# A change to a kernel

A Trainium2 kernel in Tile. Each change is traced through the code before it is run; then its result is given, and at the end why.

## The inputs

From the reference program:

~~~python
D_MODEL = 2048
BATCH = 1
SEQ = 512
DEPTH = 2
CHUNK = 64
N_META = 16
D_A = D_MODEL // 2
CONV_WIDTH = 31
H_B = 8
DH_B = D_MODEL // (2 * H_B)
D_C = D_MODEL // 8
H_IDX = 16
D_IDX = 64
TOPK_MAX = 256
Q_BLOCK = 128
N_BUCKETS = 32
MAX_DISTANCE = 128
D_MIX_EVEN = D_A + H_B * DH_B
EVEN_SPLITS = (D_A, D_A, D_A, H_B * DH_B, D_C, H_B * DH_B, H_IDX * D_IDX, D_IDX, H_IDX)
P_EVEN = sum(EVEN_SPLITS)
H_C = 16
DK_C = D_MODEL // H_C
DV_C = D_MODEL // H_C
D_REC = H_C * DK_C
N_EVEN = (DEPTH + 1) // 2
N_ODD = DEPTH // 2
RMS_EPS = 1e-6
LN_EPS = 1e-5
NEG_INF = -1e30
kernel_name = 'chunk_causal_hybrid_conv_dsa_hgrn2'
_drawn_inputs = setup_inputs
def setup_inputs(seed: int = 0) -> dict:
    key = jax.random.key(seed)
    ks = jax.random.split(key, 20)
    nrm = lambda k, shape, s: jax.random.normal(k, shape, jnp.float32) * s
    return {
        'x': nrm(ks[0], (BATCH, SEQ, D_MODEL), 1.0),
        'meta_tokens': nrm(ks[1], (N_META, D_MODEL), 1.0),
        'norm_gain': 1.0 + nrm(ks[2], (DEPTH, D_MODEL), 0.02),
        'final_norm_gain': 1.0 + nrm(ks[3], (D_MODEL,), 0.02),
        'rel_bias_table': nrm(ks[4], (N_BUCKETS, H_B), 0.5),
        'w_in_even': nrm(ks[5], (N_EVEN, D_MODEL, P_EVEN), D_MODEL ** -0.5),
        'conv_w': nrm(ks[6], (N_EVEN, CONV_WIDTH, D_A), CONV_WIDTH ** -0.5),
        'conv_b': nrm(ks[7], (N_EVEN, D_A), 0.01),
        'conv_ln_gain': 1.0 + nrm(ks[8], (N_EVEN, D_A), 0.02),
        'conv_ln_bias': nrm(ks[9], (N_EVEN, D_A), 0.01),
        'kv_norm_gain': 1.0 + nrm(ks[10], (N_EVEN, D_C), 0.02),
        'w_uk': nrm(ks[11], (N_EVEN, H_B, D_C, DH_B), D_C ** -0.5),
        'w_uv': nrm(ks[12], (N_EVEN, H_B, D_C, DH_B), D_C ** -0.5),
        'w_out_even': nrm(ks[13], (N_EVEN, D_MIX_EVEN, D_MODEL), D_MIX_EVEN ** -0.5),
        'w_in_odd': nrm(ks[14], (N_ODD, D_MODEL, 4 * D_REC), D_MODEL ** -0.5),
        'lb_logits': nrm(ks[15], (DEPTH, D_REC), 0.1),
        'rec_norm_gain': 1.0 + nrm(ks[16], (N_ODD, D_REC), 0.02),
        'w_out_odd': nrm(ks[17], (N_ODD, D_REC, D_MODEL), D_REC ** -0.5),
    }
def setup_inputs(seed=0):
    import zlib
    import numpy as np
    out = dict(_drawn_inputs(seed))
    spreads = {}
    factors = {'norm_gain': 2.893,
     'final_norm_gain': 8.64,
     'conv_b': 8.0,
     'conv_ln_gain': 31.73,
     'conv_ln_bias': 58.231,
     'kv_norm_gain': 8.0,
     'lb_logits': 8.0,
     'rec_norm_gain': 25.773}
    for name, (base, spread) in spreads.items():
        noise = np.random.default_rng([zlib.crc32(name.encode()), seed]).standard_normal(out[name].shape)
        drawn = base * np.exp(spread * noise) if base else spread * noise
        out[name] = __import__('jax').numpy.asarray(drawn.astype(out[name].dtype))
    for name, factor in factors.items():
        out[name] = (out[name] * factor).astype(out[name].dtype)
    return out
~~~

## The kernel

This version passes the check below. Parts that the changes do not touch are left out, as marked.

~~~python
import math
from contextlib import ExitStack
import numpy as np
import concourse.bass as bass
import concourse.bass_isa as bass_isa
import concourse.tile as tile
from concourse import mybir
from concourse._compat import with_exitstack
F32 = mybir.dt.float32
F32R = mybir.dt.float32r
F16 = mybir.dt.float16
U8 = mybir.dt.uint8
I32 = mybir.dt.int32
BF16 = mybir.dt.bfloat16
AF = mybir.ActivationFunctionType
OP = mybir.AluOpType
AX = mybir.AxisListType.X
SEQ = 512
NM = 16
T = SEQ + NM
HT = T // 2
D = 2048
KT = D // 128
HB = 8
NB = 4
TOPK = 128
CW = 31
NEG = -1e30
TAKEN = -3e38
BIG = 3e38
EPS = 1e-6
LN_EPS = 1e-5
BL = 1056
BOFF = 527
LEVELS = (1, 2, 4, 8, 16, 32, 64)
KS, QS = 2.0 ** 14, 1.0
# ... lines 37 to 43 stand in the diff
         + [([128, T], "mb", 2)] * 2)
V_G0, V_G1, V_GF = 0, 16, 32
V_CW = 48
V_CB = V_CW + 8 * CW
V_LG = V_CB + 8
V_LB = V_LG + 8
V_KV = V_LB + 8
V_LL0 = V_KV + 2
V_LL1 = V_LL0 + 16
V_RG = V_LL1 + 16
NV = V_RG + 16
S_KW, S_QI, S_C, S_GLU, S_GQ, S_GA = 0, 3, 1, 11, 27, 43
S_OE = 51
S_FQV = 67
S_G = S_FQV + 48
# ... lines 59 to 61 left out
def trunk_kernel(ctx: ExitStack, tc: tile.TileContext, x: bass.AP, w: bass.AP, wukv: bass.AP,
                 vecs: bass.AP, relt: bass.AP, onehot: bass.AP, ident_in: bass.AP,
                 lmask: bass.AP, out: bass.AP, tap=None):
    nc = tc.nc
    V, S, G, P, Q = nc.vector, nc.scalar, nc.gpsimd, nc.tensor, nc.sync
    def band(level):
        return tc.high_priority(level * 1000000)
    WGT, EVAC, SIDE, CONV = 5, 4, 3, 2
    consts = ctx.enter_context(tc.tile_pool(name="consts", bufs=1, side="left"))
    wpool = ctx.enter_context(tc.tile_pool(name="wpool", bufs=3, side="left"))
    main_ps = ctx.enter_context(tc.tile_pool(name="main_ps", bufs=3, space=bass.MemoryType.PSUM))
    side_ps = ctx.enter_context(tc.tile_pool(name="side_ps", bufs=3, space=bass.MemoryType.PSUM))
    dram = ctx.enter_context(tc.tile_pool(name="dram", bufs=1, space=bass.MemoryType.DRAM))
    def cst(shape, dt, name):
        return consts.tile(shape, dt, name=name, bufs=1)
    def ps1():
        return side_ps.tile([128, 512], F32, name="s1", bufs=4)
# ... lines 79 to 97 left out
    S.activation(ones_h, ones_c, AF.Copy, scale=2.0)
# ... lines 99 to 112 left out
    EXP = float(2 ** 23)
    queued = {}
    def all_sum(out, src, op=None):
        queued["G"] = G.partition_all_reduce(out, src, channels=128, reduce_op=op or bass_isa.ReduceOp.add)
    def half_exponent(u, total):
        V.tensor_scalar(u, total.bitcast(I32), 24, 23, op0=OP.logical_shift_right, op1=OP.logical_shift_left)
    def scale_from(total, name, pool=consts):
        u = pool.tile([128, 1], I32, name=name + "u", bufs=1)
        half_exponent(u, total)
        sc = pool.tile([128, 1], I32, name=name + "s", bufs=1)
        V.tensor_scalar(sc, u, -1.0, 204 * EXP, op0=OP.mult, op1=OP.add)
        back = pool.tile([128, 1], F32, name=name + "b", bufs=1)
        V.tensor_scalar(back, u, 1.0, -27 * EXP, op0=OP.mult, op1=OP.add)
        return sc.bitcast(F32), back
    vmax = cst([128, 8], F32, "vmax")
    vabs = cst([128, 8], F32, "vabs")
    with band(WGT + 1):
        for i, (at, n) in enumerate(((V_G0, 16), (V_G1, 16), (V_LG, 8), (V_LB, 8), (V_KV, 2), (V_RG, 16))):
# ... lines 131 to 133 left out
        V.tensor_tensor(vmax, vmax, vmax, op=OP.mult)
# ... lines 135 to 137 left out
        gains = cst([128, 2, 16], F32, "gains")
        for i, at in enumerate((V_G0, V_G1)):
            V.tensor_scalar(gains[:, i, :], vec[:, at:at + 16], xscale[i][0], None, op0=OP.mult)
    stat = cst([128, 3, 16], F32, "stat")
# ... lines 142 to 146 left out
        w32 = wpool.tile([128, 2048], F32, name="w32", bufs=3)
# ... lines 148 to 151 left out
    def square_sum(src, ss):
        junk = wpool.tile([128, 2048], BF16, name="junk", bufs=1)
        S.activation(junk[:, :src.shape[-1]], src, AF.Square, accum_out=ss)
    def scales(total, back):
        u = wpool.tile([128, 1], I32, name="u", bufs=4)
        half_exponent(u, total)
        sc = wpool.tile([128, 1], I32, name="sc", bufs=4)
        V.tensor_scalar(sc, u, -1.0, 204 * EXP, op0=OP.mult, op1=OP.add)
        inv = wpool.tile([128, 1], I32, name="inv", bufs=4)
        V.tensor_scalar(inv, u, back, None, op0=OP.add)
        return sc.bitcast(F32), inv.bitcast(F32)
    def split_weights(src, sc):
        hi = wpool.tile([128, 1024], F16, name="wh", bufs=5)
        lo = wpool.tile([128, 1024], F16, name="wl", bufs=5)
        queued["S"] = S.activation(hi, src, AF.Identity, scale=sc)
        V.scalar_tensor_tensor(lo, src, sc, hi, op0=OP.mult, op1=OP.subtract)
        return hi, lo
    def behind(name):
        return tc.issue_after(queued[name].ins) if name in queued else ExitStack()
    def load(s, back, keep=None, known=None):
        w32 = load_raw(s)
        if known is None:
            ss = wpool.tile([128, 1], F32, name="ss", bufs=4)
# ... lines 175 to 178 left out
            known = scales(total, back)
        sc, inv = known
        halves = [split_weights(w32[:, 1024 * n:1024 * (n + 1)], sc) for n in range(2)]
        return [h[0] for h in halves], [h[1] for h in halves], inv
    def bank():
# ... lines 184 to 186 left out
    def stripe(s, X, back, wide=True, order=(0, 1), ring=None, keep=None, known=None):
        cols = columns(wide)
        ring = [r or bank for r in ring or (None, None)]
        parts = [(r(), sl) for r, sl in zip(ring, cols)]
        parts = [(p[:, :sl.stop - sl.start], sl) for p, sl in parts]
        with band(WGT):
            hi, lo, inv = load(s, back, keep, known)
        for n, half in enumerate(order):
            for o, sl in parts:
                for k in range(8):
                    kt = half * 8 + k
                    xh, xl = X[kt]
                    ws = slice(k * 128, k * 128 + 128)
                    if xh.shape[-1] == SEQ:
                        sl = slice(0, SEQ)
                    P.matmul(o, hi[half][:, ws], xh[:, sl], start=n == 0 and k == 0, stop=False)
                    P.matmul(o, hi[half][:, ws], xl[:, sl], start=False, stop=False)
                    P.matmul(o, lo[half][:, ws], xh[:, sl], start=False, stop=n == 1 and k == 7)
        return parts, inv
    def raw_stripes(X, gain, todo):
        jobs = []
        for w32, m, ring in todo:
            ring = [r or bank for r in ring]
            parts = [(r(), sl) for r, sl in zip(ring, columns(True))]
# ... lines 211 to 224 left out
        for p, sl in parts:
# ... lines 226 to 228 left out
        for p, sl in parts:
            V.tensor_tensor(dst[:, sl.start - o:sl.stop - o], p[:dst.shape[0]], rstd[:dst.shape[0], sl],
                            op=OP.mult)
    def split_rounded(pool, src):
        xh = pool.tile([128, T], F32R, name="ch", bufs=2)
        xl = pool.tile([128, T], F32R, name="cl", bufs=2)
        S.activation(xh, src, AF.Identity)
        V.tensor_tensor(xl, src, xh.bitcast(F32), op=OP.subtract)
        return xh, xl
    def split(pair, src, scale):
        xh, xl = pair[:, 0, :], pair[:, 1, :]
        S.activation(xh, src, AF.Identity, scale=scale)
        V.scalar_tensor_tensor(xl, src, scale, xh, op0=OP.mult, op1=OP.subtract)
        return xh, xl
    def mean_bcast(ones, src, tmp, n=T, ring=(None, None)):
        pieces = []
        step = HT if n == T else n
        for o in range(0, n, step):
            p = (ring[len(pieces)] or ps1)()
            for j, s in enumerate(src):
                P.matmul(p[:, :step], ones, s[:, o:o + step], start=j == 0, stop=j == len(src) - 1)
            pieces.append((p[:, :step], slice(o, o + step)))
        return pieces
    def rstd_from(pieces, dst, eps, tmp=None):
        for p, sl in pieces:
            S.activation(dst[:, sl], p, AF.Ln, bias=eps)
            done = S.activation(dst[:, sl], dst[:, sl], AF.Exp, scale=-0.5)
            if tmp is not None:
                t = tmp[:, sl]
                S.activation(t, dst[:, sl], AF.Square)
                V.scalar_tensor_tensor(t, p, eps, t, op0=OP.add, op1=OP.mult)
                S.activation(t, t, AF.Identity, scale=-0.5, bias=c15)
                V.tensor_tensor(dst[:, sl], dst[:, sl], t, op=OP.mult)
        return done
    bdram = dram.tile([HB, 16, BL], F32, name="bdram")
# ... lines 264 to 290 stand in the diff
    with band(WGT + 1):
        for k in range(KT):
            shape, name, bufs = STAGE[k]
            hin = et(shape, F32, name, bufs)
            if len(shape) > 2:
                hin = hin.rearrange("p a b -> p (a b)")
            hin = hin[:, :T]
            Q.dma_start(hin, x[k])
            if k == 0:
                wkw = load_raw(S_KW, 2)
            if k in (3, 10):
                wc.append(load_raw(S_C + k // 10))
            xin.append(hin)
    sums = []
    with band(EVAC):
        for k in range(KT):
            if k in {0:("acc",2),6:("acc",2),11:("L",3)}:
                acc0 = et([128, T], F32, *{0:("acc",2),6:("acc",2),11:("L",3)}[k])
                sums.append(acc0)
                S.activation(acc0, xin[k], AF.Square)
            else:
                sq = et([128, T], F32, "sq", 3)
                S.activation(sq, xin[k], AF.Square)
                V.tensor_tensor(acc0, acc0, sq, op=OP.add)
    rstd0 = et([128, T], F32, "rstd", 1)
    with band(EVAC):
        queued["S"] = rstd_from(mean_bcast(ones_d, sums, None, ring=(pso, ps1)), rstd0, eps_r)
    with band(WGT):
# ... lines 319 to 325 stand in the diff
                       ap=[[BL - 8, nq // 8], [-1, 8], [1, ns]])
    def wk(t):
        return NM + 128 * (t + 1)
    kw = et([128, T], F32, "qh", 2)
    ps, cps = raw_stripes(xin, V_G0, [(wkw, 80, (None, None)), (wc[0], 128, (ps1, ps1))])
    cps = [cps] + raw_stripes(xin, V_G0, [(wc[1], 128, (None, ps1))])
    with band(EVAC):
        evac(kw[:80], ps, rstd0)
    wiT = et([128, NB, NM], F32, "wiT", 1)
    with band(SIDE):
        p = ps1()
        with behind("P"):
          for t in range(NB):
            P.transpose(p[:, t * NM:(t + 1) * NM], kw[64:80, NM + 128 * t:NM + 128 * (t + 1)],
                        ident[64:80, 64:80])
        V.tensor_scalar(wiT.rearrange("p a b -> p (a b)"), p[:, :NB * NM], 1.0 / 32, None, op0=OP.mult)
        ki = et([128, T], F32, "gt", 3)
        G.dma_start(ki[:64], kw[:64])
        G.dma_start(ki[64:], kw[:64])
        kih = epools["ei"].tile([128, T], F32R, name="kih", bufs=1)
        kil = epools["ei"].tile([128, T], F32R, name="kil", bufs=1)
        S.activation(kih, ki, AF.Identity)
        V.tensor_tensor(kil[:64], ki[:64], kih[:64].bitcast(F32), op=OP.subtract)
        V.tensor_tensor(kil[64:], ki[64:], ki[64:], op=OP.subtract)
    back0 = xscale[0][1]
    half0 = cst([128, 1], F32, "half0")
# ... lines 352 to 354 left out
    for j in range(2):
# ... lines 356 to 358 left out
        with band(SIDE):
            sq = et([128, T], F32, "sq", 3)
# ... lines 361 to 363 left out
    with band(SIDE):
# ... lines 365 to 369 left out
        rt = et([32, HB], F32, "rt", 1)
# ... lines 371 to 387 left out
    def keys_values(pr):
        with band(WGT):
            w32 = wpool.tile([128, 2048], F32, name="w32", bufs=3)[:, :1024]
            Q.dma_start(w32, wukv[pr])
            hi = E.tile([128, 1024], F32R, name="uh", bufs=1)
            lo = E.tile([128, 1024], F32R, name="ul", bufs=1)
            S.activation(hi, w32, AF.Copy)
            V.tensor_tensor(lo, w32, hi.bitcast(F32), op=OP.subtract)
            ss = wpool.tile([128, 1], F32, name="ss", bufs=4)
# ... lines 397 to 399 left out
        for hh in range(2):
            Kh = et([128, T], F32, "Kh", 3)
            for half in range(2):
# ... lines 403 to 405 left out
                for k in range(2):
                    ws = slice((2 * hh + k) * 128, (2 * hh + k + 1) * 128)
                    for a, b in ((hi, 0), (hi, 1), (lo, 0)):
                        P.matmul(p[:, :HT], a[:, ws], CX[k][b][:, sl], start=n == 0, stop=n == 5)
                        n += 1
                S.activation(Kh[:, sl], p[:, :HT], AF.Copy, scale=128.0 ** -0.5)
            Ks.append(Kh)
        Vs = [et([128, 5, 128], F32, "Vt", 3) for _ in range(2)]
        for Vh in Vs:
            G.memset(Vh[:, 0, :], 0.0)
        for i, (s0, ns) in enumerate(blocks):
            p = ps1()
            n = 0
            for k in range(2):
                ws = slice(512 + k * 256, 512 + (k + 1) * 256)
                for a, b in ((hi, 0), (hi, 1), (lo, 0)):
                    P.matmul(p[:ns, :256], CX[k][b][:, s0:s0 + ns], a[:, ws], start=n == 0, stop=n == 5)
                    n += 1
            for hh in range(2):
                S.activation(Vs[hh][:ns, i, :], p[:ns, hh * 128:(hh + 1) * 128], AF.Copy)
        return Ks, Vs
    M = []
    for t in range(NB):
        m = et([128, wk(t)], F32, f"mask{t}", 1)
        with band(SIDE):
            G.memset(m, 0.0)
            G.memset(m[:64, wk(t) - 64:], NEG)
        M.append(m)
    def scores(j):
# ... lines 435 to 441 stand in the diff
                S.activation(hi[hf], ps[0][0][hf], AF.Identity, scale=inv[hf])
                V.scalar_tensor_tensor(lw[hf], ps[0][0][hf], inv[hf], hi[hf].bitcast(F32),
                                       op0=OP.mult, op1=OP.subtract)
                G.dma_start(q[other], ql[hf])
        with band(SIDE):
            for t in range(NB):
                for hh in range(2):
                    h, W = 2 * j + hh, wk(t)
                    q = (qa, qb)[hh]
                    qs = slice(128 * t, 128 * (t + 1))
                    for s0, s1 in (((0, W),) if W <= 512 else ((0, HT), (HT, W))):
                        p = ps1()
                        se = max(s1, s0 + 256)
                        P.matmul(p[:, :se - s0], q[:, qs], kih[:, s0:se], start=True, stop=False)
                        P.matmul(p[:, :se - s0], q[:, qs], kil[:, s0:se], start=False, stop=True)
                        r = et([128, T], F32, "sq", 3)
                        S.activation(r[:, :s1 - s0], p[:, :s1 - s0], AF.Relu)
                        V.scalar_tensor_tensor(M[t][:, s0:s1], r[:, :s1 - s0], wiT[:, t, h:h + 1],
                                               M[t][:, s0:s1], op0=OP.mult, op1=OP.add)
    def select(t):
        with band(SIDE):
            for _ in range(TOPK // 8):
                m8 = et([128, 8], F32, "m8", 2)
                V.max(m8, M[t])
                V.match_replace(M[t], m8, M[t], TAKEN)
# ... lines 467 to 469 left out
    def glu(i):
        ps, inv = stripe(S_GLU + 2 * i, X0, half0)
        g = et([128, T], F32, "gt", 3)
        with band(EVAC):
            for p, sl in ps:
                S.activation(g[:, sl], p, AF.Tanh, scale=inv)
        ps, inv = stripe(S_GLU + 2 * i + 1, X0, back0)
        v = et([128, T], F32, "gt", 3)
        u = et([128, CW - 1 + T], F32, "u", 2)
        with band(EVAC):
            put(v, ps, inv)
            V.memset(u[:, :CW - 1], 0.0)
            V.scalar_tensor_tensor(u[:, CW - 1:], g, 1.0, v, op0=OP.add, op1=OP.mult)
        z = et([128, T], F32, "z", 8)
        eng = V
        with band(CONV):
            eng.tensor_scalar(z, u[:, :T], col(V_CW + i * CW), col(V_CB + i), op0=OP.mult, op1=OP.add)
            for j in range(1, CW):
# ... lines 488 to 495 stand in the diff
            S.activation(dst, a, AF.Tanh, scale=0.5)
            V.scalar_tensor_tensor(dst, dst, 1.0, a, op0=OP.add, op1=OP.mult)
    MB = []
    def attend(h, qh, gb, Kh, Vt):
        o = pso()
        def softmax(t, nq, q0, W):
            e = et([128, T], F32, "L", 3)
            G.dma_start(e[:nq, :W], bias_rows(h, q0, nq, 0, W))
            if t is not None:
                G.dma_start(e[:, :W], M[t], accum_op=OP.add)
            L = e
            st = et([128, 4], F32, "st", 3)
            parts = ((0, W),) if W <= 512 else ((0, HT), (HT, W))
            for i, (s0, s1) in enumerate(parts):
                p = ps1()
                P.matmul(p[:nq, :s1 - s0], qh[:, q0:q0 + nq], Kh[:, s0:s1], start=True, stop=True)
                V.tensor_tensor_reduce(L[:nq, s0:s1], p[:nq, :s1 - s0], e[:nq, s0:s1], -1.0,
                                       st[:nq, i - 1:i] if i else BIG, OP.add, OP.min,
                                       st[:nq, i:i + 1])
            i = len(parts) - 1
            S.activation(L[:nq, :W], L[:nq, :W], AF.Exp, bias=st[:nq, i:i + 1], scale=-1.0,
                         accum_out=st[:nq, 2:3])
            V.reciprocal(st[:nq, 3:4], st[:nq, 2:3])
            S.activation(L[:nq, :W], L[:nq, :W], AF.Identity, scale=st[:nq, 3:4])
            return L
        for t in range(NB):
            q0, W = NM + 128 * t, wk(t)
            L = softmax(t, 128, q0, W)
            pt = et([128, 5, 128], F32, "pt", 2)
# ... lines 525 to 531 left out
            for j in range(t + 2):
                P.matmul(o[:, 128 * t:128 * (t + 1)], Vt[:, j, :], pt[:, j, :],
                         start=j == 0, stop=j == t + 1)
        mb = et([128, T], F32, "mb", 2)
        V.tensor_tensor(mb[:, NM:], o, gb[:, NM:], op=OP.mult)
        L = softmax(None, NM, 0, NM)
        p = ps1()
        P.transpose(p[:NM, :NM], L[:NM, :NM], ident[:NM, :NM])
        pt = et([128, 5, 128], F32, "pt", 2)
        V.tensor_copy(pt[:NM, 0, :NM], p[:NM, :NM])
        p = ps1()
        P.matmul(p[:, :NM], Vt[:NM, 0, :], pt[:NM, 0, :NM], start=True, stop=True)
        V.tensor_tensor(mb[:, :NM], p[:, :NM], gb[:, :NM], op=OP.mult)
        if h < 6:
            Q.dma_start(mbd[h], mb)
        else:
            MB.append(mb)
    def head(h):
        if h % 2 == 0:
            with band(SIDE):
                kv.append(keys_values(h // 2))
        gb = et([128, T], F32, "gb", 2)
        gate(S_GQ + 2 * h, gb, stat[:, 1, h:h + 1])
        ps, inv = stripe(S_GQ + 2 * h + 1, X0, back0)
        qh = et([128, T], F32, "qh", 2)
        with band(EVAC):
            put(qh, ps, inv)
# ... lines 559 to 564 stand in the diff
            V.tensor_tensor(zs, Z[0], Z[1], op=OP.add)
            for i in range(2, 8):
                V.tensor_tensor(zs, zs, Z[i], op=OP.add)
            mu = et([128, T], F32, "acc", 2)
            for p, sl in mean_bcast(ones_a, [zs], None):
                S.activation(mu[:, sl], p, AF.Copy)
            vs_ = et([128, T], F32, "acc", 2)
            for i in range(8):
                V.tensor_tensor(Z[i], Z[i], mu, op=OP.subtract)
                if i == 0:
                    S.activation(vs_, Z[i], AF.Square)
                else:
                    sq = et([128, T], F32, "sq", 3)
                    S.activation(sq, Z[i], AF.Square)
                    V.tensor_tensor(vs_, vs_, sq, op=OP.add)
# ... lines 580 to 595 stand in the diff
            S.activation(z, z, AF.Identity, scale=col(V_LG + i), bias=col(V_LB + i))
            th = et([128, T], F32, "gt", 3)
            S.activation(th, z, AF.Tanh, scale=0.5)
# ... lines 599 to 635 stand in the diff
    rstd1 = r2p.tile([128, T], F32, name="rstd1", bufs=1)
    acc1 = U.tile([128, T], F32, name="acc1", bufs=1)
    back1 = xscale[1][1]
    gss = r2p.tile([128, 16, 2], F32, name="gss", bufs=1)
    gstat = r2p.tile([128, 16], F32, name="gstat", bufs=1)
    oss = r2p.tile([128, 16, 2], F32, name="oss", bufs=1)
    raws = []
    def early_load(s):
        for o in (0, 1024):
            raw = ht([128, 1024], F32, "gw", 2)
            S.dma_start(raw, w[s, :, o:o + 1024])
            raws.append(raw)
    H1 = []
    HIN = []
    def residual0():
# ... lines 651 to 673 stand in the diff
    ps0 += raw_stripes(H1, V_G1, [(wv, 128, (ps1, ps1))])
    with band(EVAC):
        with tc.issue_after(done.ins):
            S.preload_act_table_set("natural_log_exp_and_others")
        rstd_from(mean_bcast(ones_d, [acc1], None), rstd1, eps_r)
    X1 = []
    with band(WGT):
# ... lines 681 to 687 stand in the diff
    def ht(shape, dt, name, bufs=1):
        return hp.tile(shape, dt, name=name, bufs=bufs)
    with band(SIDE):
        l0, l1 = vec[:, V_LL0:V_LL0 + 16], vec[:, V_LL1:V_LL1 + 16]
        lmx = ht([128, 16], F32, "lmx")
        V.tensor_tensor(lmx, l0, l1, op=OP.max)
        loglb = ht([128, 16], F32, "loglb")
        log1m = ht([128, 16], F32, "log1m")
        V.tensor_tensor(loglb, l1, lmx, op=OP.subtract)
        V.tensor_tensor(log1m, l0, lmx, op=OP.subtract)
        le0 = ht([128, 16], F32, "le0")
        le1 = ht([128, 16], F32, "le1")
        S.activation(le0, log1m, AF.Exp)
        S.activation(le1, loglb, AF.Exp)
        V.tensor_tensor(le0, le0, le1, op=OP.add)
        S.activation(le0, le0, AF.Ln)
        V.tensor_tensor(loglb, loglb, le0, op=OP.subtract)
        V.tensor_tensor(log1m, log1m, le0, op=OP.subtract)
# ... lines 706 to 710 left out
        for i in range(2):
            pair = [ht([128, 2, SEQ], F16, f"kt{i}{c}") for c in "hl"]
# ... lines 713 to 721 left out
        S.activation(hi, src, AF.Copy, scale=scale)
        V.scalar_tensor_tensor(lo, src, scale, hi, op0=OP.mult, op1=OP.subtract)
    def pairs(out, kh, kl, qh, ql):
        P.matmul(out, kh, qh, start=True, stop=False)
        P.matmul(out, kh, ql, start=False, stop=False)
        return P.matmul(out, kl, qh, start=False, stop=True)
    def rec_head(h, fz, q, v):
# ... lines 729 to 731 left out
        S.activation(a, a, AF.Exp, scale=-1.0)
        S.activation(a, a, AF.Ln, bias=1.0)
        b = ht([128, T], F32, "tb", 2)
        V.scalar_tensor_tensor(b, fz, 0.0, a, op0=OP.max, op1=OP.add)
        k = ht([128, T], F32, "k", 2)
        S.activation(k, b, AF.Exp, scale=-1.0, bias=log1m[:, hc])
        V.scalar_tensor_tensor(a, fz, 0.0, a, op0=OP.min, op1=OP.subtract)
# ... lines 739 to 743 left out
        S.activation(sg, sg, AF.Exp, scale=-1.0)
        S.activation(sg, sg, AF.Ln, bias=1.0)
        S.activation(sg, sg, AF.Exp, scale=-1.0)
        V.tensor_tensor(q, q, sg, op=OP.mult)
# ... lines 748 to 758 left out
        def parts(slot, m, kall, q0):
            kh, kl, qh, ql = cur
# ... lines 761 to 763 left out
        def products():
            kh, kl, qh, ql = cur
            p = ps1()
            def slot(i):
                for j in range(NB):
                    ks, qs = slice(128 * j, 128 * (j + 1)), slice(64 * j, 64 * (j + 1))
                    last = pairs(p[:, 256 * i + 64 * j:256 * i + 64 * (j + 1)], kh[:, i, ks], kl[:, i, ks],
                                 qh[:, i, qs], ql[:, i, qs])
                return last
# ... lines 773 to 832 left out
        on = ht([128, SEQ], F32, ("on", "on8")[h // 8], 9)
        sq = ht([128, SEQ], F32, "sg", 2)
# ... lines 835 to 837 left out
        sl = ht([128, SEQ], F32R, "sl", 1)
        V.tensor_tensor(sl, sq, sh.bitcast(F32), op=OP.subtract)
        rs = ht([128, SEQ], F32, "rs", 1)
        p = ps1()
        P.matmul(p, ones_h, sh, start=True, stop=False)
        P.matmul(p, ones_h, sl, start=False, stop=True)
        rstd_from([(p, slice(0, SEQ))], rs, eps_r)
        V.tensor_tensor(on, o, rs, op=OP.mult)
# ... lines 846 to 855 left out
        for dst, i in ((fz, 0), (q, 1), (v, 2)):
# ... lines 857 to 870 left out
    HS = SEQ // 2
# ... lines 872 to 888 left out
        V.tensor_reduce(gsum, gss, axis=AX, op=OP.add)
# ... lines 890 to 895 left out
        V.tensor_scalar(ginv, gu, back1, None, op0=OP.add)
# ... lines 897 to 903 left out
    def group(i):
        xa, xb = ON[i], ON[8 + i]
        t1, t2 = slice(0, HS), slice(HS, SEQ)
# ... lines 907 to 917 left out
    def pair_scales(c):
        sl = slice(4 * c, 4 * c + 4)
        with band(EVAC):
            V.tensor_reduce(oq[:, 0, sl], oss[:, 8 * c:8 * c + 8, :].rearrange("p (a b) c -> p a (b c)", b=2),
                            axis=AX, op=OP.add)
# ... lines 923 to 930 left out
    for i in range(8):
        for h in (i, 8 + i):
            hc = slice(h, h + 1)
            ps, inv = stripe(S_G + h, X1, back1, wide=False, known=(gsc[:, hc], ginv[:, hc]))
            g = ht([128, T], F32, "ta", 2)
            th = ht([128, T], F32, "tb", 2)
            with band(EVAC):
                put(g[:, :SEQ], ps, inv)
                S.activation(th[:, :SEQ], g[:, :SEQ], AF.Tanh, scale=0.5)
                V.scalar_tensor_tensor(g[:, :SEQ], th[:, :SEQ], 1.0, g[:, :SEQ], op0=OP.add, op1=OP.mult)
            with band(SIDE):
                V.scalar_tensor_tensor(ON[h], ON[h], col(V_RG + h), g[:, :SEQ], op0=OP.mult, op1=OP.mult)
            with band(CONV), behind("S"):
                if raws:
                    for c in range(2):
                        square_sum(raws.pop(0), oss[:, ahead - 1, c:c + 1])
                if ahead < KT:
# ... lines 948 to 953 left out
    acc2 = ht([128, SEQ], F32, "sg", 2)
    H2 = [None] * KT
    def add_square(n, sl, gain=True):
        h2 = H2[n]
        if n == 0:
            S.activation(acc2[:, sl], h2[:, sl], AF.Square)
            sq = None
        else:
            sq = ht([128, SEQ], F32, "q", 2)
            last = S.activation(sq[:, sl], h2[:, sl], AF.Square)
            if n < KT - 1:
                V.tensor_tensor(acc2[:, sl], acc2[:, sl], sq[:, sl], op=OP.add)
# ... lines 966 to 996 stand in the diff
    def pair_stripes(n):
        p = n // 2
        w11, s1, s2, w12, s3, s4, w22 = pair_weights(p)
        inv, ninv = oinv[:, p:p + 1], oninv[:, p:p + 1]
        with band(EVAC):
            residual(n)
# ... lines 1003 to 1010 stand in the diff
            S.activation(c1, a, AF.Identity, scale=inv)
            V.tensor_tensor(ha[:, t2], ha[:, t2], c1, op=OP.add)
            hb2 = hb.rearrange("p (a b) -> p a b", a=2)
            V.tensor_tensor(hb2, hb2, c1[:, None, :].to_broadcast([128, 2, HS]), op=OP.subtract)
        product(c, s1, y1)
        with band(EVAC):
            add(hb[:, t2], c, ninv)
        product(b, s2, u2)
        with band(EVAC):
            add(ha[:, t2], b, ninv)
        product(a, w12, x21, start=False)
        with band(EVAC):
            add(ha[:, t1], a, inv)
        product(b, s3, z3, start=False)
        with band(EVAC):
            add(hb[:, t2], b, inv)
        product(c, s4, x22, start=False)
        with band(EVAC):
            add(ha[:, t2], c, inv)
            add_square(n, slice(0, SEQ))
        product(b, w22, z4, start=False)
        with band(EVAC):
            add(hb[:, t1], b, inv)
            add_square(n + 1, slice(0, SEQ))
    for n in range(0, KT - 2, 2):
        pair_stripes(n)
    with band(WGT):
        for n in (KT - 2, KT - 1):
            residual(n)
        W = {n: load(S_OO + n, oback, known=(osc[:, 7:8], oinv[:, 7:8])) for n in (KT - 2, KT - 1)}
    for c in range(2):
        tk = slice(c * HS, (c + 1) * HS)
        for n in (KT - 2, KT - 1):
            p = bank()[:, :HS]
            hi, lo, inv = W[n]
# ... lines 1046 to 1050 left out
        with band(EVAC):
            sq, last = got
# ... lines 1053 to 1062 left out
        with band(EVAC if c else SIDE):
            at = 0
# ... lines 1065 to 1068 left out
                    o = wpool.tile([128, 2048], F32, name="w32", bufs=3)
# ... lines 1070 to 1083 left out
def _layout(inputs):
# ... lines 1085 to 1090 left out
    at = 0
# ... lines 1092 to 1098 left out
    order = [("kw", 0)] + [("c", j) for j in range(2)] + [("qi", j) for j in range(8)]
# ... lines 1100 to 1136 left out
def kernel(**inputs):
# ... lines 1138 to 1143 left out
    for name in _ORDER:
        arrays[f"in_{name}_dram"] = lay[name]
        args.append(nc.dram_tensor(f"in_{name}_dram", lay[name].shape,
                                   mybir.dt.from_np(lay[name].dtype), kind="ExternalInput").ap())
    args.append(nc.dram_tensor("out_0_dram", (KT, 128, SEQ), F32, kind="ExternalOutput").ap())
# ... lines 1149 to 1153 left out
~~~

## The check

Each version is built for the chip and then run in the instruction-level simulator with its race detector on. The run must end, and the outputs must be finite and agree with the reference within bounds. A version can fail by a data race, a semaphore race, a deadlock, NaN or inf, wrong values, a read of memory that it has not written, or a refusal by the build. The simulator fills memory that was never written with NaN and refuses most reads of bytes that still belong to an earlier tile. Tile gives a tile its slot at its first write; tiles of one tag take their slots in the order in which the code first writes them, while other ready work may be reordered; a deadlock over slots is found when the kernel is built.

## Change 1, to the kernel above

~~~diff
--- before.py
+++ after.py
@@ -37,7 +37,7 @@
 EROLE = {"gt": "em", "gb": "em", "qh": "em", "rstd": "em", "u": "em",
          "z": "ec", "acc": "ec", "sq": "ec",
          "Kh": "ek", "Vt": "ek",
-         "wiT": "ei", "ki": "ei", "rt": "ei", "m8": "ei",
+         "kih": "ei", "kil": "ei", "wiT": "ei", "ki": "ei", "rt": "ei", "m8": "ei",
          "mask0": "ei", "mask1": "ei", "mask2": "ei", "mask3": "ei"}
 EVEN = "g0 s0 g1 s1 g2 s2 g3 s3 s4 s5 s6 s7 k0 k1 k2 k3 h0 h1 h2 g4 g5 h3 g6 h4 h5 g7 n0 h6 h7".split()
 STAGE = ([([128, T], "z", 8)] * 8 + [([128, T], "Kh", 3)] * 3 + [([128, 5, 128], "Vt", 3)] * 3
@@ -264,27 +264,31 @@
     mbd = dram.tile([HB, 128, T], F32, name="mbd")
     h1d = dram.tile([KT, 128, T], F32, name="h1d")
     osum = [[dram.tile([128, 1024], F32, name=f"os{p}{i}") for i in range(4)] for p in range(7)]
-    def sum_steps(sa, sb, d):
-        a1, a2, b1, b2 = w[sa, :, :1024], w[sa, :, 1024:], w[sb, :, :1024], w[sb, :, 1024:]
+    esum = [[dram.tile([128, 1024], F32, name=f"es{p}{i}") for i in range(4)] for p in range(8)]
+    def sum_steps(sa, sb, d, first=0):
+        k1, k2 = slice(first, first + 1024), slice(1024 - first, 2048 - first)
+        a1, a2, b1, b2 = w[sa, :, k1], w[sa, :, k2], w[sb, :, k1], w[sb, :, k2]
         return [[(d[0], b1, 0), (d[2], a1, 0)], [(d[0], b2, 1), (d[2], b1, 1)], [(d[1], d[0], 0)],
                 [(d[1], a1, 1)], [(d[3], d[1], 0)], [(d[3], a2, 1)]]
-    def waves(first, sums):
-        steps = [sum_steps(first + 2 * p, first + 2 * p + 1, d) for p, d in enumerate(sums)]
+    def waves(first, sums, at=0):
+        steps = [sum_steps(first + 2 * p, first + 2 * p + 1, d, at) for p, d in enumerate(sums)]
         return [t for h in range(len(sums) + 5) for p in range(len(sums)) if 0 <= h - p < 6 for t in steps[p][h - p]]
     def send(todo, n):
         with band(CONV), behind("G"):
             for _ in range(min(n, len(todo))):
                 dst, src, add = todo.pop(0)
                 G.dma_start(dst, src, accum_op=OP.add if add else OP.bypass)
-    r1 = tc.tile_pool(name="r1", bufs=KT, side="left")
-    r1p = r1.__enter__()
+    xp = ctx.enter_context(tc.tile_pool(name="xp", bufs=KT, side="left"))
+    r1 = tc.tile_pool(name="r1", bufs=2, side="left")
+    E = r1.__enter__()
     ev = ExitStack()
-    epools = {}
+    epools = {"es": E, "ek": E}
     def et(shape, dt, name, bufs):
         return epools[EROLE.get(name, "es")].tile(shape, dt, name=name, bufs=bufs)
-    for role in ("ec", "es", "ek", "ei", "em"):
+    for role in ("ec", "ei", "em"):
         epools[role] = ev.enter_context(tc.tile_pool(name=role, bufs=2, side="right"))
-    E = epools["ek"]
+    def wide(dt=F32):
+        return E.tile([128, 2 * T], dt, name="pa", bufs=4)
     X0 = []
     xin = []
     wc = []
@@ -319,7 +323,7 @@
         for k in range(KT):
             t = et([128, T], F32, "sq", 3)
             V.tensor_tensor(t, xin[k], rstd0, op=OP.mult)
-            X0.append(split(r1p.tile([128, 2, T], F16, name="x", bufs=KT), t, gains[:, 0, k:k + 1]))
+            X0.append(split(xp.tile([128, 2, T], F16, name="x", bufs=KT), t, gains[:, 0, k:k + 1]))
     def bias_rows(h, q0, nq, s0, ns):
         return bass.AP(tensor=bdram.tensor,
                        offset=bdram.offset + h * 16 * BL + s0 - q0 + BOFF,
@@ -435,7 +439,7 @@
         ps, inv = stripe(S_QI + j, X0, back0, wide=False)
         qab = E.tile([128, 2 * SEQ], F32R, name=("uh", "ul")[j % 2], bufs=1)
         qa, qb = qab[:, :SEQ], qab[:, SEQ:]
-        ql = epools["ei"].tile([128, SEQ], F32R, name="ql", bufs=1)
+        ql = wide(F32R)[:, :SEQ]
         lo, up = slice(0, 64), slice(64, 128)
         with band(EVAC):
             for q, hi, lw, hf, other in ((qa, qa, ql, lo, up), (qb, ql, qb, up, lo)):
@@ -488,8 +492,8 @@
                 eng.scalar_tensor_tensor(z, u[:, j:j + T], col(V_CW + i * CW + j), z,
                                          op0=OP.mult, op1=OP.add)
         Z.append(z)
-    def gate(s, dst, keep):
-        ps, inv = stripe(s, X0, back0, keep=keep)
+    def gate(s, dst, keep=None, known=None):
+        ps, inv = stripe(s, X0, back0, keep=keep, known=known)
         a = et([128, T], F32, "gt", 3)
         with band(EVAC):
             put(a, ps, inv)
@@ -559,6 +563,19 @@
         with band(SIDE):
             attend(h, qh, gb, kv[-1][0][h % 2], kv[-1][1][h % 2])
     kv = []
+    gas = cst([128, 8, 2], F32, "gas")
+    seen = []
+    left = [(i, n) for i in range(8) for n in range(2)]
+    def foresee(count):
+        with band(CONV), behind("S"):
+            while seen:
+                raw, ss = seen.pop(0)
+                square_sum(raw, ss)
+            for _ in range(min(count, len(left))):
+                i, n = left.pop(0)
+                raw = wide()[:, :1024]
+                S.dma_start(raw, w[S_GA + i, :, 1024 * n:1024 * (n + 1)])
+                seen.append((raw, gas[:, i, n:n + 1]))
     def layer_norm():
         with band(CONV):
             zs = et([128, T], F32, "acc", 2)
@@ -580,16 +597,106 @@
             rz = et([128, T], F32, "acc", 2)
             rstd_from(mean_bcast(ones_a, [vs_], None), rz, eps_l)
         return rz
+    def mix_scale():
+        with band(SIDE):
+            sums = cst([128, 8], F32, "mxb")
+            for i in range(3):
+                V.tensor_reduce(sums[:, i:i + 1], stat[:, i, :], axis=AX, op=OP.add)
+            c = [sums[:, i:i + 1] for i in range(8)]
+            sq = [vmax[:, i:i + 1] for i in range(6)]
+            V.tensor_scalar(c[3], sq[2], 2048.0, None, op0=OP.mult)
+            V.scalar_tensor_tensor(c[3], sq[3], 2.0, c[3], op0=OP.mult, op1=OP.add)
+            V.tensor_tensor(c[3], c[3], c[0], op=OP.mult)
+            V.scalar_tensor_tensor(c[4], c[2], 256.0, sq[4], op0=OP.mult, op1=OP.mult)
+            V.tensor_tensor(c[4], c[4], c[1], op=OP.mult)
+            V.tensor_tensor(c[3], c[3], c[4], op=OP.add)
+            V.scalar_tensor_tensor(c[5], c[3], 16 * 2049.0, sq[0], op0=OP.mult, op1=OP.mult)
+            mscale, mback = scale_from(c[5], "mx")
+            V.tensor_scalar(c[6], mscale, 0.25, None, op0=OP.mult)
+            V.tensor_scalar(c[7], mscale, 0.5, None, op0=OP.mult)
+        return c[6], c[7], mback
+    later = waves(S_OE, esum, 1024)
     for step in EVEN:
         what, i = step[0], int(step[1:])
         if what == "n":
             rz = layer_norm()
         else:
             {"g": glu, "s": scores, "k": select, "h": head}[what](i)
+            if what in "gh" and what + str(i) not in ("g0", "g1", "g2", "g3"):
+                foresee(2)
+                send(later, 6)
+    foresee(0)
+    gaq = cst([128, 3, 8], I32, "gaq")
+    with band(EVAC):
+        gsum0 = cst([128, 8], F32, "gsum0")
+        V.tensor_reduce(gsum0, gas, axis=AX, op=OP.add)
+        all_sum(stat[:, 0, :8], gsum0)
+        half_exponent(gaq[:, 0, :], stat[:, 0, :8])
+        V.tensor_scalar(gaq[:, 1, :], gaq[:, 0, :], -1.0, 204 * EXP, op0=OP.mult, op1=OP.add)
+        V.tensor_scalar(gaq[:, 2, :], gaq[:, 0, :], back0, None, op0=OP.add)
+    gasc, gainv = gaq[:, 1, :].bitcast(F32), gaq[:, 2, :].bitcast(F32)
+    mxq = mix_scale()
+    t1, t2 = slice(0, HT), slice(HT, T)
+    XA = [None] * 8
+    PA, PB, PC, PD = ([None] * 8 for _ in range(4))
+    def stage(i):
+        if i >= 6:
+            XA[i] = MB[i - 6]
+            return
+        shape, dt, name, bufs = (([128, CW - 1 + T], F32, "u", 2), ([128, T], F32R, "kih", 1),
+                                 ([128, T], F32R, "kil", 1))[(0, 0, 1, 2, 0, 0)[i]]
+        XA[i] = et(shape, dt, name, bufs)[:, :T].bitcast(F32)
+        with band(SIDE), behind("G"):
+            G.dma_start(XA[i], mbd[i])
+    whole, parts = [], []
+    def form(half=False):
+        if half:
+            return parts.pop(0)
+        if not whole:
+            return xp.tile([128, 2, T], F16, name="x", bufs=KT)
+        return whole.pop(0)()
+    def slot(name, shape, bufs, dt=F32):
+        def get():
+            t = et(shape, dt, name, bufs)
+            if len(shape) > 2:
+                t = t.rearrange("p a b -> p (a b)")
+            return t[:, :T].bitcast(F16).rearrange("p (a b) -> p a b", a=2)
+        return get
+    def attention_form(i):
+        x = XA[i]
+        with band(SIDE):
+            V.tensor_tensor(x[:, t2], x[:, t1], x[:, t2], op=OP.subtract)
+            if i % 2 == 0:
+                pairs_of.append(wide().bitcast(F16).rearrange("p (c a b) -> p c a b", c=2, a=2))
+            PA[i] = split(pairs_of[-1][:, i % 2], x, mxq[1])
+    def mixed_forms(i):
+        x, z = XA[i], MA[i]
+        with band(SIDE):
+            PB[i] = split(form(), z, mxq[0])
+            V.scalar_tensor_tensor(z[:, t2], x[:, t2], 2.0, z[:, t2], op0=OP.mult, op1=OP.add)
+            V.scalar_tensor_tensor(x[:, t1], x[:, t1], 2.0, z[:, t2], op0=OP.mult, op1=OP.subtract)
+            V.tensor_tensor(z[:, t1], z[:, t1], z[:, t2], op=OP.subtract)
+            PC[i] = split(form(), z, mxq[0])
+            if not parts:
+                last = xp.tile([128, 2, T], F16, name="x", bufs=KT).rearrange("p a b -> p (a b)")
+                parts.extend(last[:, c * T:(c + 1) * T].rearrange("p (a b) -> p a b", a=2) for c in range(2))
+            PD[i] = split(form(True), x[:, t1], mxq[0])
+    pairs_of = []
+    whole.extend(slot(n, [128, T], 2, F32R) for n in ("ch", "ch", "cl", "cl"))
+    KV = [slot("Kh", [128, T], 3), slot("Vt", [128, 5, 128], 3)]
+    whole.extend(KV * 2)
+    whole.extend([slot("L", [128, T], 3)] * 3 + [slot("pt", [128, 5, 128], 2)] * 2 + KV)
+    for name in ("uh", "ul"):
+        u = E.tile([128, 1024], F32R, name=name, bufs=1).bitcast(F16)
+        parts.extend(u[:, c * T:(c + 1) * T].rearrange("p (a b) -> p a b", a=2) for c in range(3))
     MA = []
     for i in range(8):
         ga = et([128, T], F32, "gb", 2)
-        gate(S_GA + i, ga, stat[:, 0, i:i + 1])
+        gate(S_GA + i, ga, known=(gasc[:, i:i + 1], gainv[:, i:i + 1]))
+        for n in ((0, 1, 2, 3), (4,), (5,), (), (), (), (6,), (7,))[i]:
+            stage(n)
+        if i < 6:
+            attention_form(i)
         with band(SIDE):
             z = Z[i]
             V.tensor_tensor(z, z, rz, op=OP.mult)
@@ -599,37 +706,11 @@
             V.scalar_tensor_tensor(z, th, 1.0, z, op0=OP.add, op1=OP.mult)
             V.tensor_tensor(z, z, ga, op=OP.mult)
         MA.append(z)
-    if tap:
-        tap("ma7", MA[7])
-    MX = [None] * KT
-    with band(SIDE):
-        sums = cst([128, 8], F32, "mxb")
-        for i in range(3):
-            V.tensor_reduce(sums[:, i:i + 1], stat[:, i, :], axis=AX, op=OP.add)
-        c = [sums[:, i:i + 1] for i in range(8)]
-        sq = [vmax[:, i:i + 1] for i in range(6)]
-        V.tensor_scalar(c[3], sq[2], 2048.0, None, op0=OP.mult)
-        V.scalar_tensor_tensor(c[3], sq[3], 2.0, c[3], op0=OP.mult, op1=OP.add)
-        V.tensor_tensor(c[3], c[3], c[0], op=OP.mult)
-        V.scalar_tensor_tensor(c[4], c[2], 256.0, sq[4], op0=OP.mult, op1=OP.mult)
-        V.tensor_tensor(c[4], c[4], c[1], op=OP.mult)
-        V.tensor_tensor(c[3], c[3], c[4], op=OP.add)
-        V.scalar_tensor_tensor(c[5], c[3], 2049.0, sq[0], op0=OP.mult, op1=OP.mult)
-        mscale, mback = scale_from(c[5], "mx")
-        V.tensor_scalar(c[6], mscale, 0.25, None, op0=OP.mult)
-        V.tensor_scalar(c[7], mscale, 0.5, None, op0=OP.mult)
-        for i in range(8):
-            shape, name = (([128, T], "Kh"), ([128, 5, 128], "Vt"))[i % 2]
-            mb = MB[i - 6] if i >= 6 else et(shape, F32, name, 3)
-            if len(mb.shape) > 2:
-                mb = mb.rearrange("p a b -> p (a b)")[:, :T]
-            if i < 6:
-                Q.dma_start(mb, mbd[i])
-            MX[8 + i] = split(r1p.tile([128, 2, T], F16, name="mx" if i < 7 else "x", bufs=7 if i < 7 else KT), mb, c[7])
-        for i in range(8):
-            MX[i] = split(r1p.tile([128, 2, T], F16, name="x", bufs=KT), MA[i], c[6])
+        if i >= 6:
+            attention_form(i)
+        mixed_forms(i)
     ev.close()
-    r2 = tc.tile_pool(name="r2", bufs=KT, side="right", reuse_waits="tile")
+    r2 = tc.tile_pool(name="r2", bufs=1, side="right", reuse_waits="tile")
     r2p = r2.__enter__()
     up = tc.tile_pool(name="up", bufs=2, side="right", reuse_waits="tile")
     U = up.__enter__()
@@ -651,23 +732,112 @@
         hin = U.tile([128, T], F32, name="h1", bufs=KT)
         G.dma_start(hin, x[len(HIN)])
         HIN.append(hin)
-    for n in range(KT):
-        with band(EVAC):
-            while len(HIN) < min(KT, n + 3):
+    spare = []
+    def half_load(src):
+        if not spare:
+            t = wpool.tile([128, 2048], F32, name="w32", bufs=3)
+            spare.extend((t[:, 1024:], t[:, :1024]))
+        t = spare.pop()
+        Q.dma_start(t, src)
+        return t
+    def product(p, ws, xs, start=True, stop=True, resume=True):
+        hi, lo = ws
+        for k in range(8):
+            sl = slice(k * 128, k * 128 + 128)
+            xh, xl = xs[k]
+            for i, (wt, xt) in enumerate(((hi, xh), (hi, xl), (lo, xh))):
+                P.matmul(p, wt[:, sl], xt, start=start and k == i == 0, stop=stop and k == 7 and i == 2,
+                         skip_group_check=stop and not start and resume)
+    def cut(X, sl):
+        return [(xh[:, sl], xl[:, sl]) for xh, xl in X]
+    def add(dst, p, scale):
+        V.scalar_tensor_tensor(dst, p, scale, dst, op0=OP.mult, op1=OP.add)
+    def first_square(n):
+        nonlocal done
+        if n == 0:
+            done = S.activation(acc1, HIN[n], AF.Square)
+        else:
+            sq = U.tile([128, T], F32, name="sq1", bufs=3)
+            done = S.activation(sq, HIN[n], AF.Square)
+            V.tensor_tensor(acc1, acc1, sq, op=OP.add)
+        S.dma_start(h1d[n], HIN[n])
+    def fourth(src):
+        t = U.tile([128, 1024], F32, name="w4", bufs=3)
+        Q.dma_start(t, src)
+        return t
+    def pair_begin(p):
+        d = esum[p]
+        with band(WGT):
+            w11, s1 = half_load(w[S_OE + 2 * p, :, 1024:]), half_load(d[0])
+            w12, w22 = fourth(w[S_OE + 2 * p, :, :1024]), fourth(w[S_OE + 2 * p + 1, :, :1024])
+            ss = wpool.tile([128, 4], F32, name="ss4", bufs=2)
+            with behind("S"):
+                for i, v in enumerate((w11, s1, w12, w22)):
+                    square_sum(v, ss[:, i:i + 1])
+            one = wpool.tile([128, 2], F32, name="ss", bufs=4)
+            V.tensor_reduce(one[:, 0:1], ss, axis=AX, op=OP.add)
+            all_sum(one[:, 1:2], one[:, 0:1])
+            sc, inv = scales(one[:, 1:2], mback)
+            ninv = wpool.tile([128, 1], F32, name="ninv", bufs=4)
+            V.tensor_scalar(ninv, inv, -1.0, None, op0=OP.mult)
+            return (w11, s1, w12, w22), (sc, inv, ninv)
+    def pair_corner(p, raw, scale, ring):
+        sc, inv, ninv = scale
+        with band(WGT):
+            w11, s1 = split_weights(raw[0], sc), split_weights(raw[1], sc)
+        with band(EVAC):
+            while len(HIN) < min(KT, 2 * p + 4):
                 residual0()
-        hin = HIN[n]
-        ps, inv = stripe(S_OE + n, MX, mback, order=(1, 0))
-        with band(EVAC):
-            for p, sl in ps:
-                V.scalar_tensor_tensor(hin[:, sl], p, inv, hin[:, sl], op0=OP.mult, op1=OP.add)
-            H1.append(hin)
-            if n == 0:
-                done = S.activation(acc1, hin, AF.Square)
-            else:
-                sq = U.tile([128, T], F32, name="sq1", bufs=3)
-                done = S.activation(sq, hin, AF.Square)
-                V.tensor_tensor(acc1, acc1, sq, op=OP.add)
-            S.dma_start(h1d[n], hin)
+        ha, hb = HIN[2 * p], HIN[2 * p + 1]
+        a, b, c = [ring()[:, :HT] for _ in range(3)]
+        product(a, w11, x11)
+        with band(EVAC):
+            c1 = U.tile([128, T], F32, name="sq1", bufs=3)[:, :HT]
+            S.activation(c1, a, AF.Identity, scale=inv)
+            V.tensor_tensor(ha[:, t2], ha[:, t2], c1, op=OP.add)
+            hb2 = hb.rearrange("p (a b) -> p a b", a=2)
+            V.tensor_tensor(hb2, hb2, c1[:, None, :].to_broadcast([128, 2, HT]), op=OP.subtract)
+        product(c, s1, y1)
+        with band(EVAC):
+            add(hb[:, t2], c, ninv)
+        return a, b, c
+    def pair_rest(p, raw, scale, banks, following):
+        sc, inv, ninv = scale
+        a, b, c = banks
+        d = esum[p]
+        ha, hb = HIN[2 * p], HIN[2 * p + 1]
+        with band(WGT):
+            s2, s3, s4 = [half_load(v) for v in d[1:]]
+            s2, w12, s3 = split_weights(s2, sc), split_weights(raw[2], sc), split_weights(s3, sc)
+        nxt = pair_begin(following) if following < 8 else None
+        with band(WGT):
+            s4, w22 = split_weights(s4, sc), split_weights(raw[3], sc)
+        for bank_, wt, xs, first, dst, scl in ((b, s2, u2, True, ha[:, t2], ninv), (a, w12, x21, False, ha[:, t1], inv),
+                                               (b, s3, z3, False, hb[:, t2], inv), (c, s4, x22, False, ha[:, t2], inv),
+                                               (b, w22, z4, False, hb[:, t1], inv)):
+            product(bank_, wt, xs, start=first)
+            with band(EVAC):
+                add(dst, bank_, scl)
+                if wt is s4:
+                    first_square(2 * p)
+                elif wt is w22:
+                    first_square(2 * p + 1)
+        return nxt
+    mback = mxq[2]
+    done = None
+    H1 = HIN
+    x11, y1 = cut(PA, t1), cut(PA, t2)
+    x21, x22 = cut(PB, t1), cut(PB, t2)
+    z4, u2 = cut(PC, t1), cut(PC, t2)
+    z3 = PD
+    begun = [pair_begin(0), pair_begin(1)]
+    banks = [pair_corner(p, *begun[p], (bank, ps1)[p]) for p in range(2)]
+    for p in range(8):
+        if p > 1:
+            banks.append(pair_corner(p, *begun[p], bank))
+        nxt = pair_rest(p, *begun[p], banks[p], p + 2 if p == 0 else p + 1 if p > 1 else 8)
+        if nxt:
+            begun.append(nxt)
     with band(WGT):
         wfz, wv = load_raw(S_FQV), load_raw(S_FQV + 2)
     ps0 = raw_stripes(H1, V_G1, [(wfz, 128, (None, None))])
@@ -681,7 +851,7 @@
         for n in range(KT):
             t = U.tile([128, T], F32, name="sq1", bufs=3)
             V.tensor_tensor(t, H1[n], rstd1, op=OP.mult)
-            X1.append(split(r2p.tile([128, 2, T], F16, name="x", bufs=KT), t, gains[:, 1, n:n + 1]))
+            X1.append(split(xp.tile([128, 2, T], F16, name="x", bufs=KT), t, gains[:, 1, n:n + 1]))
     up.__exit__(None, None, None)
     r1.__exit__(None, None, None)
     hp = ctx.enter_context(tc.tile_pool(name="hp", bufs=2, side="left", reuse_waits="tile"))
@@ -966,31 +1136,13 @@
         S.activation(h2[:, sl], h2[:, sl], AF.Identity, scale=col(V_GF + n))
         return (sq, last) if n == KT - 1 else None
     def residual(n):
-        H2[n] = r2p.tile([128, SEQ], F32, name="x", bufs=KT)
+        H2[n] = xp.tile([128, SEQ], F32, name="x", bufs=KT)
         G.dma_start(H2[n], h1d[n, :, NM:])
-    spare = []
-    def half_load(src):
-        if not spare:
-            t = wpool.tile([128, 2048], F32, name="w32", bufs=3)
-            spare.extend((t[:, 1024:], t[:, :1024]))
-        t = spare.pop()
-        Q.dma_start(t, src)
-        return t
     def pair_weights(p):
         sa, sb, d = S_OO + 2 * p, S_OO + 2 * p + 1, osum[p]
         with band(WGT):
             return [split_weights(half_load(v), osc[:, p:p + 1])
                     for v in (w[sa, :, :1024], d[0], d[1], w[sa, :, 1024:], d[2], d[3], w[sb, :, 1024:])]
-    def product(p, ws, xs, start=True, stop=True, resume=True):
-        hi, lo = ws
-        for k in range(8):
-            sl = slice(k * 128, k * 128 + 128)
-            xh, xl = xs[k]
-            for i, (wt, xt) in enumerate(((hi, xh), (hi, xl), (lo, xh))):
-                P.matmul(p, wt[:, sl], xt, start=start and k == i == 0, stop=stop and k == 7 and i == 2,
-                         skip_group_check=stop and not start and resume)
-    def cut(X, sl):
-        return [(xh[:, sl], xl[:, sl]) for xh, xl in X]
     t1, t2 = slice(0, HS), slice(HS, SEQ)
     x11, x21, x22 = cut(MO[:8], t1), cut(MO[8:], t1), cut(MO[8:], t2)
     y1, z3, z4, u2 = cut(FA, t1), cut(FA, t2), cut(FB, t1), cut(FB, t2)
@@ -1003,8 +1155,6 @@
             residual(n + 1)
         ha, hb = H2[n], H2[n + 1]
         a, b, c = [bank()[:, :HS] for _ in range(3)]
-        def add(dst, p, scale):
-            V.scalar_tensor_tensor(dst, p, scale, dst, op0=OP.mult, op1=OP.add)
         product(a, w11, x11)
         with band(EVAC):
             c1 = ht([128, T], F32, "ta", 2)[:, :HS]
~~~

### Trace

1. Hunks, in order.
 - `kih`/`kil` get role `ei`, their existing pool.
 - `sum_steps`/`waves` gain an offset, and DRAM `esum` holds 8×4 tiles.
 - `xp` (left, tag `x`, 16 slots) replaces `r1p`'s `x`. `r1` becomes `E`, holding roles `es` and `ek`, with tag `pa` (4 slots of 4224 B).
 - `ql` moves to `pa`.
 - `gate` takes `known`; `foresee` fills `gas` through `pa`.
 - `mix_scale` becomes a function. New forms PA to PD live in reused slots (`ch`, `cl`, `Kh`, `Vt`, `L`, `pt`, `uh`, `ul`, `x`).
 - The 16-stripe output loop becomes `pair_begin`/`pair_corner`/`pair_rest`, with tags `w32` (3), `w4` (3), `wh`/`wl` (5), `ss4`, `ninv` and PSUM rings `bank`/`ps1`.
 - X1 and H2 move to `xp`; the helpers move up.

2. `waves(S_OE, esum, 1024)`: k1 = 1024:2048 and k2 = 0:1024, so every source is 1024 wide. The default 0 gives the old halves. Each pair has 2+2+1+1+1+1 = 8 steps, and eight pairs make 64. `send(later, 6)` runs for g4..g7 and h0..h7, 12 calls and 72 places, so all 64 are issued. `foresee(2)` on the same 12 calls covers the 16 entries of `left`, and `foresee(0)` drains the last `seen`. Every column of `gas` is written before `V.tensor_reduce(gsum0, gas, ...)`.

3. Does space grow? Per partition, old: `x` 16×2112 + `mx` 7×2112 = 48576, plus `ql` 2048, sum 50624. New: `xp` 33792 + `pa` 16896 = 50688. That is 64 B more, plus a few hundred bytes for `gas`, `gaq`, `gsum0`, `ss4` and `ninv`. The absolute total needs constants that are left out. In the later phase the right side loses 16×2112 of `r2` `x`, gains `w4` at 12288, and keeps `h1` at 33792. Growth is small, so no refusal is shown.

4. Is `pa` able to stall? In `foresee`, at most two raw tiles sit in `seen`, and their readers are emitted at the next call before new tiles are taken. `ql` is read within `scores` only by engine operations and its DMA. `pairs_of` takes four tiles after `foresee(0)`. The readers of earlier tiles precede them in code, so nothing circles here.

5. Forms: `whole` holds 4+4+3+2+2 = 15 getters, and `form()` is called 16 times, so one call takes an `xp` tile. `parts` has six halves, for i = 0..5; at i = 6 `last` takes an `xp` tile, the 17th of tag `x`. It needs X0[0] released, which the matmuls of `gate(S_GA + 7, ...)` still read, and that gate stands later in the code. Do those matmuls need anything from `mixed_forms(6)`? They take weights, `wh`/`wl`, banks and X0. The `gt` tile of gate 7 waits only on earlier `gt` tiles, consumed before `mixed_forms(6)`. The `gb` slot is that of gate 5. No cycle. The tag has `Kh` three times and `Vt` three times against 3 slots each, and head 7's readers are earlier in the code.

6. `stage(4)` and `stage(5)` reuse the two `u` slots of XA[0] and XA[1]. They are called at i = 1 and i = 2, after `mixed_forms(0)` and `mixed_forms(1)`. The order closes it.

7. PSUM in the pairs: pair 0 takes three from `bank`, pair 1 three of the four `s1` slots. Pair 2 takes `bank` again after `pair_rest(0)`. Each of a, b and c starts with one `start` product and is continued later, with one accumulation group per bank, which fits what the Trainium skill says in PSUM — Partial Sum Buffer about `first_mm` clearing a bank.

8. `w32` halves by hand: tile 1 = w11, s1 of pair 0; tile 2 = the same of pair 1; tile 3 = s2, s3 of pair 0; tile 4 = s4 of pair 0 and w11 of pair 2. Tile 4 wants tile 1's slot, whose last readers are the splits in `pair_corner(0)`. That is earlier in the code and consistent.

9. `w4` by hand. `begun = [pair_begin(0), pair_begin(1)]` runs before any corner or rest. Each `pair_begin` does `w12, w22 = fourth(...), fourth(...)`, each a new tile of `name="w4", bufs=3`. First writes are therefore w12(0), w22(0), w12(1), w22(1): four tiles for three slots. The fourth load cannot get a slot until one of the earlier three is released.

10. Who releases them? w12(0) is read by `square_sum` and then by `split_weights(raw[2], sc)` in `pair_rest(0)`. w22(0) is read later still, by `split_weights(raw[3], sc)` in the same call. w12(1) is split in `pair_rest(1)`. So w22(1) waits for the split of w12(0) at the earliest.

11. Could that split run early? Its data, w12(0) and the scale of pair 0, are ready. It writes tags `wh` and `wl`. The code's order of first writes there is: `pair_corner(0)` w11(0) #1, s1(0) #2; `pair_corner(1)` w11(1) #3, s1(1) #4; `pair_rest(0)` s2(0) #5, w12(0) #6, s3(0) #7. Tiles of one tag are first written in code order, so #6 follows #3 and #4. Other ready work may be moved, but not this pair of writes past each other.

12. What does #3 need? `split_weights(raw[0], sc)` with the `sc` of pair 1. That comes from `scales(one[:, 1:2], mback)`, after `all_sum(one[:, 1:2], one[:, 0:1])`, after `V.tensor_reduce(one[:, 0:1], ss, ...)`, which reads all four columns of `ss4`. The fourth column is `square_sum(v, ss[:, 3:4])` with v = w22(1), whose load is the one waiting in step 9.

13. The cycle: load of w22(1) → release of w12(0) → `wh` #6 → `wh` #3 → scale of pair 1 → square sum of w22(1) → load of w22(1). Does a later pair show the same? For p = 2, `pair_rest(2)` splits w12(2) before `pair_begin(3)` and w22(2) just after it. There w12(3) and w22(3) take the spare slot and the slot of w12(2), so the steady state works. Only the doubled start has four live `w4` tiles.

14. Weighing: the values of the Winograd-like recombination were not checked to the end, but the cycle of step 13 needs no timing. It follows from 4 tiles in 3 slots and the fixed order of `wh`, and it is met while the kernel is being built, before any value or race can appear. The forecast is a deadlock over the slots of `w4` and `wh`.

Verdict before the run: it deadlocks (chance of passing: 5 in 100).

### Result

The version deadlocked.

~~~text
DeadlockException: Deadlock detected!
Tile w4_8724 (needed by I-8725, InstDMACopy from kernel.py::766) is waiting for a slot of tag 'w4' (without tag= or offset=, a tile's tag is its name) of pool 'up' (bufs=3); all of that tag's slots are held by w4_8695, w4_8697, w4_8722.
Tile w32_8904 (needed by I-8905, InstDMACopy from kernel.py::741) is waiting for a slot of tag 'w32' (without tag= or offset=, a tile's tag is its name) of pool 'wpool' (bufs=3); all of that tag's slots are held by w32_8719, w32_8886, w32_8889.
If the tiles on a line above must be live at the same time, raise bufs= for their tag or give some of them another tag.
  line 1299, in kernel: with _tile.TileContext(nc, schedule_with_timeline_sim=True) as tc:
~~~

## Trying a fix

Steps 9 to 13 found it: `w4_8724` is w22(1), and its three holders are w12(0), w22(0) and w12(1). `w32_8904`, likely s1(2), follows from the stalled corner of pair 1. A fourth buffer costs 4096 B; a spare `w32` half, forgotten after the loop, costs nothing.

~~~diff
--- before.py
+++ after.py
@@ -770,5 +770,6 @@
         with band(WGT):
             w11, s1 = half_load(w[S_OE + 2 * p, :, 1024:]), half_load(d[0])
-            w12, w22 = fourth(w[S_OE + 2 * p, :, :1024]), fourth(w[S_OE + 2 * p + 1, :, :1024])
+            w12 = fourth(w[S_OE + 2 * p, :, :1024])
+            w22 = (half_load if p == 1 else fourth)(w[S_OE + 2 * p + 1, :, :1024])
             ss = wpool.tile([128, 4], F32, name="ss4", bufs=2)
             with behind("S"):
@@ -839,4 +840,5 @@
         if nxt:
             begun.append(nxt)
+    spare.clear()
     with band(WGT):
         wfz, wv = load_raw(S_FQV), load_raw(S_FQV + 2)
~~~

Only three `w4` tiles are live at the start, so the scale of pair 1 no longer waits for w12(0). The third `w32` tile holds w22(1) and s2(0) until `pair_rest(1)`; the other two slots recycle in code order, so no new cycle appears. The 41 halves leave one over, which `spare.clear()` drops before `pair_weights`. No space is added. Unchecked values, or a race in the new forms, are the remaining risk. Chance of passing: 66 in 100.

The patched version passed the check.

The run confirms that the slot cycle is gone and that the build fits; the patched version was not run on a chip. The patch cures the fault for the check and keeps both early starts. It gives up one `w32` slot, two halves, until `pair_rest(1)`, so fewer halves can be loaded ahead. `spare.clear()` was not tested alone. No second printed place needs the same mend.

## Why change 1 failed

The deciding rule is the check's statement that tiles of one tag are first written in code order. It turns a load that lacks a slot into a cycle when the release it waits for stands behind a first write of `wh` that needs that same load. Before the change there was no `w4` tag, and each `stripe` call in the output loop loaded its weights and split them before the next one began. Moving w22(1) to a `w32` half removes its wait for w12(0).

On a chip. The build stops while the instructions are being ordered, so no program exists and nothing reaches a chip.

The trace in hindsight. The forecast was right, and steps 9 to 13 reached the printed wait, the fourth `w4` load and its three holders. They also gave the return path through `wh` and the scale of pair 1, which the message does not print. Step 14 speaks of the slots of `wh`; the message names `w4` and `w32`, and `wh` enters only by its order of first writes.

Step 13 overstates with "Only the doubled start has four live `w4` tiles". Once `pair_begin(2)` has been called inside `pair_rest(0)`, w22(0), w12(1), w22(1), w12(2) and w22(2) are all unsplit in code order, which is five. That adds no cycle, because the splits of w22(0) and w12(1) need no `w4` load of pair 2. The patched version has four there, for three slots, and passes.

Step 8 recounts correctly as far as it goes; it ends at w11 of pair 2, one tile before the s1 load that likely is the second line of the message.

Step 1 leaves `pa` out of its list of slots for PA to PD; `pairs_of` puts PA there, as step 4 sees.

Step 2 says that `foresee(0)` drains the last `seen`. Eight calls of `foresee(2)` load the 16 entries of `left` and the ninth drains `seen`, so `foresee(0)` finds it empty. Every column of `gas` is still written before the reduce.

Step 3 left its space total open, and its "Growth is small" is not shown for the later phase. Roles `es` and `ek` now sit in `r1` and stay open until `r1.__exit__`, where `ev.close()` freed them before. The patched version adds no tile space and passes, which settles that the build fits.

To carry over. When a software pipeline is primed with two stages before any consumer runs, count the tiles of each tag taken by then against `bufs=`. For the first one over, trace whether the release it needs stands behind a first write, in any tag, that depends on that same load.
